# A change to a kernel

A Trainium2 kernel in raw Bass. Each change is traced through the code before it is run; then its result is given, and at the end why.

## The inputs

From the reference program:

~~~python
D_MODEL = 1024
BATCH = 1
SEQ = 256
DEPTH = 2
CHUNK = 64
Q_BLOCK = 128
N_A_LAYERS = DEPTH // 2
N_B_LAYERS = DEPTH - N_A_LAYERS
DIFF_HEADS = 8
DIFF_HEAD_DIM = D_MODEL // (2 * DIFF_HEADS)
DIFF_V_DIM = 2 * DIFF_HEAD_DIM
SB_HEADS = 16
SB_HEAD_DIM = D_MODEL // SB_HEADS
PEER_HEADS = 8
PEER_N_KEYS = 128
PEER_N_EXPERTS = PEER_N_KEYS * PEER_N_KEYS
PEER_TOPK = 16
PEER_QUERY_DIM = 128
PEER_HALF = PEER_QUERY_DIM // 2
PEER_TOKEN_BLOCK = 128
ROPE_THETA = 10000.0
LN_EPS = 1e-5
RMS_EPS = 1e-5
DEEPNORM_ALPHA = (2.0 * DEPTH) ** 0.25
DEEPNORM_BETA = (8.0 * DEPTH) ** -0.25
DEPTH_2 = 4
N_MIXERS = 3
D_FF = 4 * D_MODEL
RMS_EPS_2 = 1e-6
N_BUCKETS = 32
MAX_DISTANCE = 128
N_BIAS_HEADS = 16
A_HEADS = 16
A_HEAD_DIM = 64
IDX_HEADS = 8
IDX_DIM = 64
TOPK_MAX = 256
A_IN = A_HEADS * A_HEAD_DIM + 2 * A_HEAD_DIM + IDX_HEADS * IDX_DIM + IDX_DIM + IDX_HEADS
B_HEADS = 16
B_KV_HEADS = 4
B_HEAD_DIM = 64
WINDOW = 128
B_IN = (B_HEADS + 2 * B_KV_HEADS) * B_HEAD_DIM
def setup_inputs(seed=0):
    out = dict(first_inputs(seed))
    for name, value in second_inputs(seed + 1).items():
        if name != "x":
            out[name + "_2"] = value
    return out
def setup_inputs(seed=0):
    import zlib
    import numpy as np
    out = dict(_drawn_inputs(seed))
    spreads = {}
    factors = {'a_q_gain_2': 8.0,
     'a_k_gain_2': 8.0,
     'b_q_gain_2': 8.0,
     'b_k_gain_2': 8.0,
     'c_q_a_gain_2': 8.0,
     'c_kv_a_gain_2': 8.0,
     'c_q_gain_2': 8.0,
     'c_k_gain_2': 8.0}
    for name, (base, spread) in spreads.items():
        noise = np.random.default_rng([zlib.crc32(name.encode()), seed]).standard_normal(out[name].shape)
        drawn = base * np.exp(spread * noise) if base else spread * noise
        out[name] = __import__('jax').numpy.asarray(drawn.astype(out[name].dtype))
    for name, factor in factors.items():
        out[name] = (out[name] * factor).astype(out[name].dtype)
    return out
~~~

## The kernel

This version passes the check below. Parts that the changes do not touch are left out, as marked.

~~~python
import itertools
import math
from contextlib import ExitStack
import numpy as np
import concourse.bass as bass
from concourse import mybir
F32 = mybir.dt.float32
F32R = mybir.dt.float32r
U32 = mybir.dt.uint32
I32 = mybir.dt.int32
ALU = mybir.AluOpType
ACT = mybir.ActivationFunctionType
AX = mybir.AxisListType
P = 128
T = 256
NT = T // P
D = 1024
KB = D // P
BANK = 512
# ... lines 20 to 23 left out
HD = 64
HEADS = 16
DIFF_V = 128
PEER_HEADS, PEER_KEYS, TOPK, SEL = 8, 128, 16, 128
IDX_HEADS, K_SEL = 8, 64
KV_HEADS = 4
Q_RANK, KV_RANK, NOPE, ROPE, QK = 256, 128, 64, 32, 96
# ... lines 31 to 62 left out
DIAGONALS = 4
# ... lines 64 to 71 left out
STICK_TURN, PIECE_COLS = 8, 256
# ... lines 73 to 104 left out
        at, width = CONST_COLS[name]
# ... lines 106 to 137 left out
        self.sem, self.total = sem, 0
    def plan(self, n=1):
        before = self.total
# ... lines 141 to 144 left out
        self.bank, self.filled, self.freed, self.free = bank, filled, freed, freed - 1
# ... lines 146 to 153 left out
def build(nc, A, out):
    es = ExitStack()
    with es:
# ... lines 157 to 171 left out
        qT = heads_arena[:, 0:HEADS * T].rearrange("p (b t) -> p b t", t=T)
        kT = heads_arena[:, HEADS * T:2 * HEADS * T].rearrange("p (b t) -> p b t", t=T)
# ... lines 174 to 195 left out
        relus8 = scratch[:, 0:IDX_HEADS * T].rearrange("p (b k) -> p b k", b=IDX_HEADS)
# ... lines 197 to 209 left out
        sums = sb("sums", [P, 64])
# ... lines 211 to 251 left out
        psum = [es.enter_context(nc.psum_tensor(f"psum{b}", [P, BANK], F32)) for b in range(8)]
# ... lines 253 to 273 left out
        psum_filled = [sem(f"psum_filled{b}") for b in range(8)]
        psum_freed = [sem(f"psum_freed{b}") for b in range(8)]
# ... lines 276 to 314 left out
        relu_used = Counter(sem("relu_used"))
# ... lines 316 to 342 left out
        def group(bank, times=1, fill=True):
            g = Group(bank, fills[bank] + 1, frees[bank] + 1)
            fills[bank] += times if fill else 0
            frees[bank] += times
            return g
# ... lines 348 to 364 left out
        def in_weights(flat, n, slot, g):
            slot_uses[slot] += 1
            return halved_chunk(flat, n, weights[:, slot, :], weight_loaded[slot], 16 * slot_uses[slot], (psum_filled[g.bank], g.filled))
# ... lines 368 to 371 left out
        class Projection:
            def __init__(self, pieces, slot=None, by_tile=False):
                self.chunks, at, todo = [], 0, []
                for n, (src, rows, width) in enumerate(pieces):
                    c = chunk(src, rows, width, None if slot is None else slot + n)
                    self.chunks.append(c)
                    for c0 in range(0, width, BANK):
                        w = min(BANK, width - c0)
# ... lines 380 to 383 left out
                self.blocks = [block + (group(b % 8),) for b, block in enumerate(todo)]
                for c in self.chunks:
                    c.after = slot_release[c.slot]
                    g = [b for b in self.blocks if b[0] is c][-1][-1]
                    slot_release[c.slot] = (psum_filled[g.bank], g.filled)
# ... lines 389 to 391 left out
        class TileProjection:
# ... lines 393 to 396 left out
            def plan(self, t, *which):
                blocks = []
                for n in which:
                    c = self.chunks[n]
                    for c0 in range(0, c.width, BANK):
                        blocks.append((c, c0, self.at[n] + c0, min(BANK, c.width - c0), t, group(self.banks[self.turn % len(self.banks)])))
                        self.turn += 1
                    g = blocks[-1][-1]
                    slot_release[c.slot] = (psum_filled[g.bank], g.filled)
                return blocks
        class Turn:
            def __init__(self, parts, banks=tuple(range(8))):
                self.groups = [(srcs, dst, group(banks[n % len(banks)])) for n, (srcs, dst) in enumerate(parts)]
# ... lines 410 to 420 left out
        class Attention:
            def __init__(self, dv, n=NT * HEADS):
                self.dv, self.n = dv, n
                self.per = BANK // dv
# ... lines 425 to 427 left out
            def plan(self, first, last, paired=False):
                if paired:
                    for n in range(first // 2, last // 2):
                        g = group(n % 3)
# ... lines 432 to 434 left out
                else:
                    self.s += [group(u % 3) for u in range(first, last)]
                self.t += [group(3 + u % 3) for u in range(first, last)]
                self.v += [group(6 + g % 2, fill=False) for g in range(first // self.per, last // self.per)]
                return self
        half_uses, half_release = [0, 0], [None, None]
        class Piece:
            def __init__(self, src, n, bank, rows=KB):
# ... lines 443 to 447 left out
                self.group = group(bank)
                half_release[self.half] = (psum_filled[bank], self.group.filled)
# ... lines 450 to 457 left out
        class Second:
            def __init__(self):
# ... lines 460 to 465 left out
                for j in range(n):
                    self.s.append([group(2 + m) for m in range(2)])
                    self.turned.append(group(4 + j % 2))
                self.values = [group(6 + j % 2, fill=False) for j in range(n // 2)]
                self.o_turn = maps_turned(1, (4, 5))
                self.out = self.o_turn.done
                half_release[:] = [(psum_filled[self.block[-1].bank], self.block[-1].filled)] * 2
# ... lines 473 to 475 left out
                self.scores = [group(4 + b) for b in range(4)]
        class Stick:
            def __init__(self, t):
# ... lines 479 to 490 left out
                self.s = [group(4 + b % 2) for b in range(self.n)]
                self.later = [group((6, banks[1])[b % 2]) for b in range(self.n)]
                self.out = [group(7, fill=False) for _ in range(2)]
                first = len(self.pieces)
                self.o = [Piece(src, first + n, banks[n % 2]) for n, src in enumerate(column_pieces(A["w_o_b"][0], 0))]
                self.peer_turn = Turn(turn_tile(x, xT, t), banks)
                self.peer_q = [Piece(src, first + 4 + n, banks[n % 2]) for n, src in enumerate(column_pieces(A["peer_w_q"][1], 0))]
                self.scores = [group(4 + b) for b in range(4)]
            def heads(self, b):
                return range(4 * b, 4 * b + 4) if self.t == 0 else range(2 * b, 2 * b + 2)
# ... lines 501 to 507 stand in the diff
                downs = down.rearrange("(n p k c) -> n p k c", p=P, k=PIECE_FF // P, c=D)
                half = PIECES // 2
                self.order = [("up", 0), ("up", 1)]
                for n in range(half - 2):
                    self.order += [("up", n + 2), ("down", n)]
                self.order += [("down", half - 2), ("down", half - 1)]
                self.src = [ups[n] if kind == "up" else downs[n] for kind, n in self.order]
                self.first_after = [slot_release[n // 2] for n in range(SPLIT_SLOTS)]
                self.split_after = [None, None, slot_release[2], slot_release[3]]
                self.landed = [raw_landed[q % SPLIT_SLOTS].plan(16) + 16 for q in range(PIECES)]
                self.high0, self.low0, self.used0 = high_ready.plan(PIECES), low_ready.plan(PIECES), piece_used.plan(PIECES)
# ... lines 519 to 521 left out
                self.up = [[group(4 + n % 2 * 2 + b, fill=False) for b in range(2)] for n in range(half)]
                self.down = [[group(2 * t + c, fill=False) for c in range(2)] for t in range(NT)]
                self.down0 = down_done.plan(1)
                for n in range(2):
                    slot_release[n] = (low_ready.sem, self.low0 + PIECES)
                    slot_release[2 + n] = (piece_used.sem, self.used0 + PIECES)
# ... lines 528 to 531 left out
        def plan_mixed(w):
            return [group(2 * (w % NT) + half, fill=False) for half in range(2)]
# ... lines 534 to 542 left out
        def diff_block(t, n, bank):
            return (diff_chunks[n], 0, n * SLOT_COLS, SLOT_COLS, t, group(bank))
# ... lines 545 to 552 left out
        bias_row_group = group(7)
# ... lines 554 to 556 left out
        diff_out_blocks = [(c, 0, n * SLOT_COLS, SLOT_COLS, 0, group(1 + n)) for n, c in enumerate(diff_out_chunks)]
# ... lines 558 to 560 left out
        peer_chunks = [halved_chunk(A["peer_w_q"][0], 0, high_heads, high_heads_loaded, 32, (psum_filled[released.bank], released.filled)),
                       in_weights(A["peer_w_q"][0], 1, 3, later_blocks[3][-1])]
        peer_q = [group(6)]
        peer_scores = [group(0), group(1)]
        for n, bank in ((4, 2), (5, 3), (1, 4)):
            later_blocks[n] = diff_block(1, n, bank)
        peer_q.append(group(7))
        peer_scores += [group(5), group(6)]
# ... lines 569 to 594 left out
        class Layer:
# ... lines 596 to 608 left out
            def plan_selected(self):
# ... lines 610 to 621 left out
                def key_turn(t):
                    return Turn(turn_tile(y[:, :, (HEADS + 2) * HD:(HEADS + 2 + IDX_HEADS) * HD], qT[:, KB:KB + 4, :], t, blocks=4)
                                + turn_tile(kdup, kT, t, blocks=2), (6, 7))
# ... lines 625 to 632 left out
                q0 = Turn(turn_tile(y, qT, 0), (4, 5))
                self.in1[0] = p.plan(1, 0)
                self.key_turn, self.index = [k0, key_turn(1)], [index0, Index(1)]
                self.in1[1] = p.plan(1, 1)
                self.sel, self.mask0 = sel_ready.plan(NT), mask_ready.plan(NT * HEADS)
                self.plan_output(A["a_w_out"][self.i], (2, 3), q0, lambda: Turn(turn_tile(y, qT, 1), (4, 5)))
            def plan_window(self):
# ... lines 640 to 642 left out
                def head_turn(t):
                    return Turn(turn_tile(y, qT, t) + turn_tile(kdup, kT, t, blocks=KV_HEADS), (4, 5, 3))
# ... lines 645 to 654 left out
                self.sink0 = sink_asked.plan(NT * HEADS // (BANK // HD))
                sink_given.plan(NT * HEADS // (BANK // HD))
                self.plan_output(A["b_w_out"][self.i], (2, 3), turn0, lambda: head_turn(1))
            def plan_latent(self):
# ... lines 659 to 667 left out
                def head_turn(t):
                    return Turn(turn_tile(y, qT, t, blocks=HEADS, width=QK) + turn_tile(k96, kT, t, blocks=HEADS, width=QK),
# ... lines 670 to 704 left out
        def heads_of(kind):
            def half(h):
                return slice(HD * (h % 2), HD * (h % 2) + HD)
            if kind == "latent":
                return (lambda h, t: qT[0:QK, h, t * P:(t + 1) * P], lambda h, nk: kT[0:QK, h, 0:nk],
                        lambda h, b: latent_v[:, b, h * HD:(h + 1) * HD])
            q = lambda h, t: qT[half(h), h // 2, t * P:(t + 1) * P]
            if kind == "diff":
                return None, None, lambda h, b: y[:, b, 2 * D + h // 2 * DIFF_V:2 * D + (h // 2 + 1) * DIFF_V]
            if kind == "selected":
                return q, lambda h, nk: kT[half(h), 0, 0:nk], lambda h, b: y[:, b, D + HD:D + 2 * HD]
            if kind == "window":
                g = HEADS // KV_HEADS
                return (q, lambda h, nk: kT[half(h), h // g, 0:nk],
                        lambda h, b: y[:, b, D + (KV_HEADS + h // g) * HD:D + (KV_HEADS + h // g + 1) * HD])
            return (q, lambda h, nk: kT[half(h), h // 2, 0:nk], lambda h, b: y[:, b, D + h * HD:D + (h + 1) * HD])
        KINDS = ("selected", "window", "latent")
        def paired_keys(kind, h, nk):
            at = {"selected": 2, "window": h // (HEADS // KV_HEADS) * 2}[kind]
            return kT[:, at:at + 2, 0:nk]
        def pair_cols(u, nk):
            return slice(u % 2 * nk, u % 2 * nk + nk)
# ... lines 727 to 730 left out
        def _(sp):
# ... lines 732 to 797 left out
            sp.wait_ge(psum_filled[scored.bank], scored.filled)
# ... lines 799 to 832 left out
        def _(pe):
# ... lines 834 to 836 left out
            def copied(g):
                pe.wait_ge(psum_freed[g.bank], g.freed)
            def turns(turn, first=0, last=None):
                for srcs, dst, g in turn.groups[first:last]:
                    bank_free(g)
                    rows = dst.shape[0]
                    for j, src in enumerate(srcs):
                        n = src.shape[0]
                        mm = pe.transpose(psum[g.bank][0:rows, j * P:j * P + n], src, identity[0:n, 0:n])
                    mm.then_inc(psum_filled[g.bank], 1)
            def project(blocks, block0=0, turned=None, source=xT, in_parts=False, second_half=None):
                slot_chunk = None
                for n, (c, c0, _, w, t, g) in enumerate(blocks):
# ... lines 850 to 853 left out
                    for k in range(c.rows):
# ... lines 855 to 860 left out
                        mm = pe.matmul(psum[g.bank][:, 0:w], source[:, block0 + k, t * P:(t + 1) * P],
                                       c.columns(k, c0, w), start=(k == 0), stop=(k == c.rows - 1))
                    mm.then_inc(psum_filled[g.bank], 1)
            def query_chunk(c, g):
                pe.wait_ge(c.sem, c.loaded)
                bank_free(g)
                for j in range(SLOT_COLS // P):
                    for k in range(KB):
                        mm = pe.matmul(psum[g.bank][:, j * P:(j + 1) * P], c.columns(k, j * P, P),
                                       xT[:, k, 0:P], start=(k == 0), stop=(k == KB - 1))
                mm.then_inc(psum_filled[g.bank], 1)
# ... lines 872 to 878 left out
            def map_scores(g, t, h, nk):
                rows = slice(HD * (h % 2), HD * (h % 2) + HD)
                pe.matmul(psum[g.bank][:, 0:nk], diff_q[t][rows, h // 2, :], diff_k[rows, h // 2, 0:nk], start=True, stop=True)\
                    .then_inc(psum_filled[g.bank], 1)
            def attend(att, kind, first=0, last=NT * HEADS, turn=None):
                q, k, v = heads_of(kind)
                for i in range(first, last + 4):
                    if i < last:
                        h, t, nk = unit(i)
                        g = att.s[i]
                        if kind == "latent":
# ... lines 890 to 893 left out
                            pe.matmul(psum[g.bank][:, 0:nk], q(h, t), k(h, nk), start=True, stop=True)\
                                .then_inc(psum_filled[g.bank], 1)
# ... lines 896 to 898 left out
                        elif i % 2 == 0:
                            bank_free(g)
                            pe.matmul(psum[g.bank][:, 0:2 * nk], qT[:, h // 2, t * P:(t + 1) * P], paired_keys(kind, h, nk),
                                      start=True, stop=True).then_inc(psum_filled[g.bank], 1)
# ... lines 903 to 906 left out
                    if first <= i - 2 < last:
                        u = i - 2
                        h, t, nk = unit(u)
# ... lines 910 to 912 left out
                        for b in range(t + 1):
                            mm = pe.transpose(psum[g.bank][:, b * P:(b + 1) * P], probs[:, u % 3, b * P:(b + 1) * P], identity)
                        mm.then_inc(psum_filled[g.bank], 1)
                    if first <= i - 4 < last:
                        u = i - 4
                        h, t, nk = unit(u)
                        g = att.v[u // att.per]
                        copied(att.t[u])
                        if u % att.per == 0:
                            bank_free(g)
                        at = u % att.per * att.dv
                        for b in range(t + 1):
                            mm = pe.matmul(psum[g.bank][:, at:at + att.dv], probsT[:, u % 3, b * P:(b + 1) * P], v(h, b),
                                           start=(b == 0), stop=(b == t))
                        mm.then_inc(unit_done.sem, 1)
            def piece_loaded_to(c):
                pe.wait_ge(piece_loaded[c.half], c.loaded)
                bank_free(c.group)
                return psum[c.group.bank]
            def turned_piece(c, t):
                to = piece_loaded_to(c)
                for j in range(2):
                    for k in range(KB):
                        mm = pe.matmul(to[:, j * P:(j + 1) * P], c.view[:, k, j * P:(j + 1) * P], xT[:, k, t * P:(t + 1) * P],
                                       start=(k == 0), stop=(k == KB - 1))
                mm.then_inc(psum_filled[c.group.bank], 1)
            def piece(c, t):
                to = piece_loaded_to(c)
                for k in range(KB):
                    mm = pe.matmul(to[:, 0:PIECE_COLS], xT[:, k, t * P:(t + 1) * P], c.view[:, k, :], start=(k == 0), stop=(k == KB - 1))
                mm.then_inc(psum_filled[c.group.bank], 1)
            def stick_scores(s, b):
# ... lines 945 to 948 left out
                for j in range(2):
# ... lines 950 to 952 left out
                    mm = pe.matmul(psum[g.bank][:, j * T:(j + 1) * T], stick_kT[:, pair, keys * P:(keys + 1) * P], stick_q[s.t][:, pair, :, :],
                                   start=(s.t > 0 and j == 0), stop=(s.t > 0 or j == 1))
                mm.then_inc(psum_filled[g.bank], 1)
            def stick_later(s, b):
# ... lines 957 to 960 left out
                if s.t == 0:
                    mm = pe.matmul(psum[g.bank][:, :], later, w, start=True, stop=True)
                else:
                    pe.matmul(psum[g.bank][:, T:2 * T], later, w[:, T:2 * T], start=True, stop=True)
                    pe.matmul(psum[g.bank][:, 0:T], later, w[:, 0:T], start=True, stop=False)
                    mm = pe.matmul(psum[g.bank][:, 0:T], ones, w[:, T:2 * T], start=False, stop=True)
                mm.then_inc(psum_filled[g.bank], 1)
            def stick_values(s, b):
# ... lines 969 to 973 left out
                for n, h in enumerate(heads):
                    to = psum[g.bank][HD * (h % 2):HD * (h % 2) + HD, h // 2 % 4 * P:(h // 2 % 4 + 1) * P]
                    for keys in range(s.t + 1):
                        mm = pe.matmul(to, y[:, keys, 2 * D + h * HD:2 * D + (h + 1) * HD], e[:, n if s.t == 0 else 2 * keys + n, :],
                                       start=(keys == 0), stop=(keys == s.t))
                mm.then_inc(unit_done.sem, 1)
            def stick_step(s, pair):
# ... lines 981 to 984 left out
                if pair in STICK_PIECES:
                    n, kind = divmod(STICK_PIECES.index(pair), 3)
# ... lines 987 to 994 left out
                for j, first in enumerate(STICK_AT[t]):
                    both = (2 * j, 2 * j + 1)
                    if pair == first:
                        pe.wait_ge(zeroed.sem, s.zeroed0 + 2)
                        copied(s.q[(2 * j + 1 if t == 0 else j)].group)
# ... lines 1000 to 1004 left out
                    if pair == first + 6:
                        copied(s.v[(2 * j + 1 if t == 0 else j)].group)
                        for b in both:
                            stick_values(s, b)
            def late_step(s, pair):
# ... lines 1010 to 1022 left out
                if pair == QUERY_SCORES:
                    pe.wait_ge(keys_loaded, s.keys)
                    for c in s.peer_q:
                        copied(c.group)
                    scores_of(s.scores)
            def second_step(s, pair):
                c, _, _, w, t, g = s.block
                if pair < KB // 2:
                    if pair == 0:
                        bank_free(g)
                    for k in (2 * pair, 2 * pair + 1):
                        mm = pe.matmul(psum[g.bank][:, 0:w], xT[:, k, t * P:(t + 1) * P], c.columns(k, 0, w),
                                       start=(k == 0), stop=(k == KB - 1))
                    if pair == KB // 2 - 1:
                        mm.then_inc(psum_filled[g.bank], 1)
# ... lines 1038 to 1040 left out
                for j, first in enumerate(SECOND_AT):
# ... lines 1042 to 1049 left out
                    if pair == first + 2:
                        pe.wait_ge(probs_ready.sem, s.probs0 + 2 * j + 2)
                        bank_free(turned)
                        for m in range(2):
                            for b in range(NT):
                                mm = pe.transpose(psum[turned.bank][:, (2 * m + b) * P:(2 * m + b + 1) * P],
                                                  second_probs[2 * (j % 2) + m][:, b * P:(b + 1) * P], identity)
                        mm.then_inc(psum_filled[turned.bank], 1)
                    if pair == first + 4:
# ... lines 1059 to 1062 left out
                        for m in range(2):
                            at = (j % 2 * 2 + m) * DIFF_V
                            for b in range(NT):
                                mm = pe.matmul(psum[g.bank][:, at:at + DIFF_V], second_probsT[j % 2][:, 2 * m + b, :],
                                               y[:, b, 2 * D + j * DIFF_V:2 * D + (j + 1) * DIFF_V], start=(b == 0), stop=(b == NT - 1))
                        mm.then_inc(unit_done.sem, 1)
# ... lines 1069 to 1083 left out
            def scores_of(groups, head0=0):
                for b, g in enumerate(groups):
                    bank_free(g)
                    for j in range(4):
                        h, c = head0 + b // 2 * 4 + j, b % 2
                        mm = pe.matmul(psum[g.bank][:, j * P:(j + 1) * P], peer_qT[c * HD:(c + 1) * HD, h, :],
                                       keysT[c * HD:(c + 1) * HD, h, :], start=True, stop=True)
                    mm.then_inc(psum_filled[g.bank], 1)
            def mix(w, pair):
# ... lines 1093 to 1095 left out
                for k in (2 * pair, 2 * pair + 1):
# ... lines 1097 to 1099 left out
                    for half, g in enumerate(mixed[w]):
                        mm = pe.matmul(psum[g.bank][:, :], diagonal[:, n % DIAGONALS, :], row[:, D + half * BANK:D + (half + 1) * BANK],
                                       start=(k == 0), stop=(k == SEL - 1))
                    mm.then_inc(value_mixed.sem, 1)
            def early_input(l, pair):
                if pair == EARLY_TURN:
                    turn_normed(l.x_turn[0], l.normed0)
                if EARLY_CHUNK <= pair < EARLY_CHUNK + KB // 2:
# ... lines 1108 to 1113 left out
                    for k in (2 * (pair - EARLY_CHUNK), 2 * (pair - EARLY_CHUNK) + 1):
                        mm = pe.matmul(psum[g.bank][:, 0:w], xT[:, k, t * P:(t + 1) * P], c.view[:, k, c0:c0 + w],
                                       start=(k == 0), stop=(k == KB - 1))
                    if pair == EARLY_CHUNK + KB // 2 - 1:
                        mm.then_inc(psum_filled[g.bank], 1)
# ... lines 1119 to 1123 left out
                        elif w == WINDOWS - 1:
                            early_input(layers[0], pair)
                        else:
                            stick_step(stick[w - 1], pair)
                        if w < WINDOWS - 1:
                            late_step(late[w], pair)
                        mix(w, pair)
            def keep_clock(g, n):
                bank_free(g)
# ... lines 1133 to 1144 stand in the diff
                def piece_ready(q, i=0):
                    pe.wait_ge(low_ready.sem, i * 4 + (m.low0 + q + 1))
                def up(n, q, i=0):
                    piece_ready(q, i)
                    w = [m.piece("up", part) for part in split_piece[q % SPLIT_SLOTS]]
                    for b, g in enumerate(m.up[n]):
                        pe.wait_ge(psum_freed[g.bank], i + g.free)
                        for k in range(KB):
                            if n == 0 and b == 0 and k % 4 == 0:
# ... lines 1154 to 1156 left out
                            mm = pe.matmul(psum[g.bank][:, 0:T], w[1][:, k, b * P:(b + 1) * P], split_x[0][:, k, :],
                                           start=False, stop=(k == KB - 1))
                    mm.then_inc(piece_used.sem, 1)
# ... lines 1160 to 1168 left out
                def up_second(n, q):
                    w = [m.piece("up", part) for part in split_piece[q % SPLIT_SLOTS]]
                    for b, g in enumerate(m.up[n]):
                        for k in range(KB):
# ... lines 1173 to 1175 left out
                            mm = pe.matmul(psum[g.bank][:, 0:T], w[1][:, k, b * P:(b + 1) * P], split_x[0][:, k, :],
                                           start=False, stop=(k == KB - 1))
                    mm.then_inc(piece_used.sem, 1)
                def halves_of(g, t):
                    return psum[g.bank][:, 0:2 * T].rearrange("p (a t) -> p a t", a=2)[:, :, t * P:(t + 1) * P]
                def down_tile(n, q, t):
                    h, w = split_hidden[n % 2], [m.piece("down", part) for part in split_piece[q % SPLIT_SLOTS]]
                    first, last = n == 0, n == PIECES // 2 - 1
                    for half in range(2):
# ... lines 1185 to 1187 left out
                        for k in range(PIECE_FF // P):
                            for a, c in PARTS:
                                mm = pe.matmul(psum[g.bank][:, :], h[a][:, k, t * P:(t + 1) * P],
                                               w[c][:, k, half * BANK:(half + 1) * BANK],
                                               start=(first and k == 0 and (a, c) == PARTS[0]),
                                               stop=(last and k == PIECE_FF // P - 1 and (a, c) == PARTS[-1]))
                    return mm
# ... lines 1195 to 1221 left out
            def selected(l):
# ... lines 1223 to 1233 left out
                index_scores(l.index[0])
# ... lines 1235 to 1238 left out
                index_scores(l.index[1])
# ... lines 1240 to 1269 left out
            def attended_out(l, t):
                groups = l.att.v[t * HEADS // l.att.per:(t + 1) * HEADS // l.att.per]
# ... lines 1272 to 1310 left out
            pe.matmul(psum[bias_row_group.bank][0:HEADS, 0:384], rel_bias[0:N_BUCKETS, :],
                      const_at("bucket_of")[0:N_BUCKETS, :], start=True, stop=True)\
                .then_inc(psum_filled[bias_row_group.bank], 1)
# ... lines 1314 to 1331 left out
        def _(act):
            def filled(g):
                act.wait_ge(psum_filled[g.bank], g.filled)
            def turns(turn, scales=None, first=0, last=None):
                for n, (srcs, dst, g) in enumerate(turn.groups[first:last]):
# ... lines 1337 to 1339 left out
                    act.activation(dst, src, ACT.Copy, scale=scales[n] if scales else 1.0).then_inc(psum_freed[g.bank], 1)
# ... lines 1341 to 1349 left out
            def exps(att, sink0=None, first=0, last=NT * HEADS):
                for u in range(first, last):
                    h, t, nk = unit(u)
                    act.wait_ge(psum_freed[att.s[u].bank], att.s[u].freed)
                    if u >= 3:
                        act.wait_ge(psum_filled[att.t[u - 3].bank], att.t[u - 3].filled)
                    act.activation(probs[:, u % 3, 0:nk], neg_logits[:, u % 3, 0:nk], ACT.Exp, bias=neg_max[:, u:u + 1],
                                   scale=-1.0, accum_out=row_sum[:, u:u + 1]).then_inc(probs_ready.sem, 1)
# ... lines 1358 to 1367 left out
            def stick_exps_of_scores(s, batches):
# ... lines 1369 to 1376 left out
                for w in ws:
                    last = then(act.activation(w, w, ACT.Exp, scale=-1.0))
# ... lines 1379 to 1394 left out
            def stick_piece(s, n, kind):
                t, g = s.t, (s.k, s.q, s.v)[kind][n].group
# ... lines 1397 to 1401 left out
                elif kind == 1:
                    for r in range(2):
                        rows = slice(HD * r, HD * r + HD)
                        last = act.activation(stick_q[t][rows, 2 * n:2 * n + 2, r, :], pairs[rows, :, :], ACT.Copy, scale=HD ** -0.5)
# ... lines 1406 to 1408 left out
            def scores_of(groups, t, head0=0):
                for b, g in enumerate(groups):
                    filled(g)
                    at = (b % 2 * PEER_HEADS + head0 + b // 2 * 4) * PEER_KEYS
                    act.activation(scores[:, t, at:at + BANK], psum[g.bank][:, :], ACT.Copy)\
                        .then_inc(psum_freed[g.bank], 1)
            def stick_step(s, pair):
# ... lines 1416 to 1418 left out
                if pair - 1 in STICK_PIECES:
                    stick_piece(s, *divmod(STICK_PIECES.index(pair - 1), 3))
# ... lines 1421 to 1428 left out
                if pair in STICK_OUTPUTS[t]:
                    stick_outputs(s, STICK_OUTPUTS[t].index(pair))
            def late_step(s, pair):
# ... lines 1432 to 1435 left out
                if QUERY_PIECES < pair <= QUERY_PIECES + 4:
                    n = pair - QUERY_PIECES - 1
                    g = s.peer_q[n].group
# ... lines 1439 to 1443 left out
            def second_step(s, pair):
# ... lines 1445 to 1448 left out
                for j, first in enumerate(SECOND_AT):
                    if pair == first + 2:
                        for m, g in enumerate(s.s[j]):
                            u, part = HEADS + 2 * j + m, second_probs[2 * (j % 2) + m]
                            act.wait_ge(psum_freed[g.bank], g.freed)
                            act.activation(part, part, ACT.Exp, bias=neg_max[:, u:u + 1], scale=-1.0,
# ... lines 1455 to 1459 left out
            def gate(w, h):
                e = slice(h * TOPK, (h + 1) * TOPK)
# ... lines 1462 to 1467 left out
            def diagonals(i):
                act.wait_ge(weights_ready.sem, i + 1)
                for n in (2 * i, 2 * i + 1):
# ... lines 1471 to 1473 left out
                    act.activation(diagonal[:, n % DIAGONALS, :], identity, ACT.Copy, scale=weight[:, k:k + 1])\
# ... lines 1475 to 1502 left out
            def experts():
                for w in range(WINDOWS):
                    for pair in range(PAIRS_IN_TILE):
# ... lines 1506 to 1517 left out
                        if w <= NT:
                            late_step(late[w], pair)
                        if pair % PAIRS == ROUTE_AT[-1] and h + 2 < PEER_HEADS:
                            gate(w, h + 2)
                        if w <= NT and pair in GATE_NEXT:
                            gate(w + 1, GATE_NEXT.index(pair))
                diagonals(WINDOWS * PAIRS_IN_TILE - 1)
            def squares(t, to):
                act.activation(to, x[:, t, :], ACT.Square, accum_out=sums[:, t:t + 1])\
# ... lines 1527 to 1538 stand in the diff
                if q >= SPLIT_SLOTS:
                    act.wait_ge(piece_used.sem, i * 4 + (m.used0 + q - SPLIT_SLOTS + 1))
                elif m.split_after[q]:
                    act.wait_ge(*m.split_after[q])
                act.activation(split_piece[n][0][:, :], raw_piece[n], ACT.Copy).then_inc(high_ready.sem, 1)
            def split_input(l, t):
                for j, (_, dst, g) in enumerate(l.mlp_turn[t].groups):
                    act.wait_ge(psum_freed[g.bank], g.freed)
                    act.activation(split_x[0][:, 4 * j:4 * j + 4, t * P:(t + 1) * P], dst, ACT.Copy).then_inc(x_high.sem, 1)
            def mlp(l):
                m = l.mlp
                def hidden_high_part(n, i=0):
                    act.wait_ge(piece_used.sem, i * 4 + (m.used0 + (2 * n - 1 if n > 1 else n + 1)))
# ... lines 1552 to 1556 left out
                    if n >= 2:
                        act.wait_ge(piece_used.sem, i * 4 + (m.used0 + 2 * n))
# ... lines 1559 to 1574 left out
            def keys_apart(part, t, at, pairs):
                srcs, _, g = part
                filled(g)
                here = slice(t * P, (t + 1) * P)
                heads = psum[g.bank][:, 0:P * pairs].rearrange("p (b t) -> p b t", t=P)
                to = kT[:, at:at + 2 * pairs, here].rearrange("p (b r) t -> p b r t", r=2)
                if len(srcs) > pairs:
                    act.activation(kT[:, 1, here], psum[g.bank][:, P:2 * P], ACT.Copy)
                for r in range(2):
                    half = slice(HD * r, HD * r + HD)
# ... lines 1585 to 1600 left out
            act.activation(scratch[0:HEADS, 0:384], psum[bias_row_group.bank][0:HEADS, 0:384], ACT.Copy, scale=HD ** 0.5)\
# ... lines 1602 to 1604 left out
            def selected(l):
# ... lines 1606 to 1616 left out
                relus(l.index[0])
# ... lines 1618 to 1621 left out
                relus(l.index[1])
# ... lines 1623 to 1646 left out
            def latent(l):
# ... lines 1648 to 1651 left out
                def queries_squared(t):
                    for b in l.q_blocks[t]:
                        act.wait_ge(psum_freed[b[-1].bank], b[-1].freed)
                    act.activation(qT[:, :, t * P:t * P + QK], y[:, t, 0:HEADS * QK].rearrange("p (h d) -> p h d", d=QK),
# ... lines 1656 to 1665 left out
                def keys_squared(t):
# ... lines 1667 to 1669 left out
                    act.activation(kT[:, :, t * P:t * P + QK], k96[:, t, :].rearrange("p (h d) -> p h d", d=QK),
# ... lines 1671 to 1725 left out
        def _(dve):
# ... lines 1727 to 1737 left out
            def filled(g):
                dve.wait_ge(psum_filled[g.bank], g.filled)
            def copied(g):
                dve.wait_ge(psum_freed[g.bank], g.freed)
# ... lines 1742 to 1771 left out
            def attend(att, kind, mask0=None, sink0=None, first=0, last=NT * HEADS, between=None):
                scale = QK ** -0.5 if kind == "latent" else HD ** -0.5
                for i in range(first, last + 5):
                    if between:
                        between(i - first)
                    if i < last:
                        h, t, nk = unit(i)
# ... lines 1779 to 1788 left out
                        dve.tensor_tensor_reduce(out=neg_logits[:, i % 3, 0:nk], in0=psum[att.s[i].bank][:, cols], in1=mask,
                                                 scale=-scale, scalar=least, op0=ALU.add, op1=ALU.min,
# ... lines 1791 to 1795 left out
                    if first <= i - 2 < last:
                        u = i - 2
                        _, _, nk = unit(u)
# ... lines 1799 to 1801 left out
                        dve.tensor_copy(probsT[:, u % 3, 0:nk], psum[att.t[u].bank][:, 0:nk]).then_inc(psum_freed[att.t[u].bank], 1)
                    u = i - 5
                    if u >= first and (u + 1) % att.per == 0:
# ... lines 1805 to 1814 left out
                        dve.tensor_tensor(to[:, t, at:at + BANK].rearrange("p (n d) -> p n d", d=att.dv),
                                          psum[g.bank][:, :].rearrange("p (n d) -> p n d", d=att.dv),
                                          each(rstd[:, 0:att.per], att.dv), ALU.mult).then_inc(psum_freed[g.bank], 1)
# ... lines 1818 to 1824 left out
            def layer_norm(k, t):
                dve.wait_ge(ln_loaded, 32 * (LN_LOAD_OF[LN_RUNS.index((k, t))] + 1))
# ... lines 1827 to 1838 left out
            def route(w, h):
# ... lines 1840 to 1864 left out
                best = slice(h * TOPK, (h + 1) * TOPK)
# ... lines 1866 to 1884 left out
            def shares(w, h):
                e = slice(h * TOPK, (h + 1) * TOPK)
# ... lines 1887 to 1901 left out
            def add_mixed(w):
                dve.wait_ge(value_mixed.sem, (w + 1) * SEL)
                for half, g in enumerate(mixed[w]):
                    part = x[:, w % NT, half * BANK:(half + 1) * BANK]
# ... lines 1906 to 1936 left out
            def late_step(s, pair):
                t = s.t
                if STICK_OUT < pair <= STICK_OUT + 4:
                    n = pair - STICK_OUT - 1
                    g, part = s.o[n].group, x[:, t, n * PIECE_COLS:(n + 1) * PIECE_COLS]
# ... lines 1942 to 1993 left out
            def second_step(s, pair):
# ... lines 1995 to 2001 left out
                for j, first in enumerate(SECOND_AT):
                    turned, probsT = s.turned[j], second_probsT[j % 2]
                    if pair == first + 2:
                        if j >= 2:
                            filled(s.turned[j - 2])
                        for m, g in enumerate(s.s[j]):
                            u = HEADS + 2 * j + m
                            filled(g)
                            dve.tensor_tensor_reduce(out=second_probs[2 * (j % 2) + m], in0=psum[g.bank][:, 0:T],
                                                     in1=chunk_mask[:, s.t, :], scale=-(HD ** -0.5), scalar=3e38, op0=ALU.add, op1=ALU.min,
# ... lines 2012 to 2017 left out
                    if pair == first + 6 and j % 2 == 1:
                        g, sums_of = s.values[j // 2], slice(HEADS + 2 * j - 2, HEADS + 2 * j + 2)
# ... lines 2020 to 2025 left out
            def experts():
# ... lines 2027 to 2046 left out
                for w in range(WINDOWS):
                    for pair in range(PAIRS_IN_TILE):
# ... lines 2049 to 2079 left out
                        elif w < WINDOWS - 1:
                            if pair == ROUTE_NEXT[0]:
                                steps = routes(w + 1)
                            if pair in ROUTE_NEXT:
                                next(steps, None)
                            if pair in SHARES_NEXT:
                                shares(w + 1, SHARES_NEXT.index(pair))
                weigh(WINDOWS * PAIRS_IN_TILE - 1)
                add_mixed(WINDOWS - 1)
                whole(layer_norm(3, 1))
            def normed_input(l, n, root):
                norm_asked(l, n)
# ... lines 2092 to 2099 stand in the diff
                        dve.tensor_scalar(s, relus8[:, h, 0:nk], w, None, ALU.mult).then_inc(relu_used.sem, 1)
                    else:
                        dve.scalar_tensor_tensor(s, relus8[:, h, 0:nk], w, s, ALU.mult, ALU.add).then_inc(relu_used.sem, 1)
                    dve.wait_ge(relu_used.sem, index.used0 + h + 1)
            def select(t):
                row, mask = sel_mask[:, t, 0:(t + 1) * P], causal_mask[:, t, 0:(t + 1) * P]
                then(dve.tensor_tensor(row, row, mask, ALU.add))
                for _ in range(K_SEL // 8):
                    then(dve.max(top8[:, t, :], row))
                    then(dve.match_replace(row, top8[:, t, :], row, TAKEN))
# ... lines 2110 to 2117 left out
            def selected_keys(l, t):
# ... lines 2119 to 2121 left out
                then(dve.tensor_scalar(w_idx[:, t, :], y[:, t, A_IN - IDX_HEADS:A_IN], IDX_HEADS ** -0.5, None, ALU.mult))
                gains = [(0, small_at(name)[:, i:i + HD]) for name in ("a_k_gain", "a_q_gain")]
                normalise(y[:, t:t + 1, D:D + HD], 1, HD, l.root[f"k{t}"], gains, RMS_EPS_2, sq_at(t, 1, HD))
                for n, at in enumerate((D, (HEADS + 2 + IDX_HEADS) * HD)):
# ... lines 2126 to 2161 left out
            def latents(l, t):
                copied((l.in0 if t == 0 else l.in1)[-1][-1])
                lat = o[:, t, 0:Q_RANK + KV_RANK]
                sq = heads_arena[:, t * BANK:t * BANK + Q_RANK + KV_RANK]
# ... lines 2166 to 2176 left out
            def latent_heads(l, t, part, done=None):
                rows, to = (y[:, t, 0:HEADS * QK], qT) if part == "q" else (k96[:, t, :], kT)
# ... lines 2179 to 2196 left out
            def split_input(l, t):
                for j, (_, dst, g) in enumerate(l.mlp_turn[t].groups):
                    dve.wait_ge(x_high.sem, l.mlp.x_high0 + 2 * t + j + 1)
                    here = (slice(None), slice(4 * j, 4 * j + 4), slice(t * P, (t + 1) * P))
# ... lines 2201 to 2230 left out
            def mlp_to_x(l, t):
# ... lines 2232 to 2234 left out
                else:
                    dve.wait_ge(piece_used.sem, m.used0 + PIECES)
                for half, g in enumerate(m.down[t]):
                    part = x[:, t, half * BANK:(half + 1) * BANK]
# ... lines 2239 to 2245 left out
            l2 = scratch[:, ROPE_COLS + BANK:ROPE_COLS + BANK + 2 * HD].rearrange("p (a d) -> p a d", a=2)
# ... lines 2247 to 2262 left out
            def selected(l):
# ... lines 2264 to 2266 left out
                index_sum(l.index[0])
                select(0)
                index_sum(l.index[1])
# ... lines 2270 to 2278 left out
            def latent(l):
# ... lines 2280 to 2284 left out
                heads_asked(qT[:, :, P:P + QK], l.q_squared[1], HEADS)
                heads_asked(kT[:, :, P:P + QK], l.k_squared[1], 2 * HEADS)
# ... lines 2287 to 2318 left out
        def _(pool):
            def gathers(w):
                rows = A["peer_uv"].rearrange("l e d -> (l e) d")
                for k in range(SEL):
# ... lines 2323 to 2327 left out
                    elif n in ring_free:
                        pool.wait_ge(psum_filled[ring_free[n].bank], ring_free[n].filled)
# ... lines 2330 to 2338 left out
            def unit_masks(l, t, before):
                for u in range(t * HEADS, (t + 1) * HEADS):
                    h, _, nk = unit(u)
# ... lines 2342 to 2345 left out
                    pool.tensor_tensor(masks[:, u % MASKS, 0:nk], bias8[:, h, T - nk:T], other, ALU.add).then_inc(mask_ready.sem, 1)
# ... lines 2347 to 2371 left out
            for l in layers:
                if l.kind == 2:
                    pool.wait_ge(heads_rooted.sem, l.rooted + 1)
                    latent_heads(y, qT, 1, rstd[:, HEADS:2 * HEADS], NOPE, small_at("c_q_gain"), second_rotated.sem)
                    pool.wait_ge(heads_rooted.sem, l.rooted + 2)
                    latent_heads(k96, kT, 1, rstd[:, 2 * HEADS:3 * HEADS], 0, small_at("c_k_gain"), second_rotated.sem)
# ... lines 2378 to 2432 left out
~~~

## The check

Each version is built for the chip and then run in the instruction-level simulator with its race detector on. The run must end, and the outputs must be finite and agree with the reference within bounds. A version can fail by a data race, a semaphore race, a deadlock, NaN or inf, wrong values, a read of memory that it has not written, or a refusal by the build. The simulator fills memory that was never written with NaN and refuses most reads of bytes that still belong to an earlier tile. The race detector takes semaphore waits and drains, with what follows from them, as order. Queue order serves between TensorE's matmuls and transposes, except in the row-tile case below; on another engine it does not order a compute instruction's write after an earlier compute instruction's read, whatever the distance. It also counts as data races, when nothing orders them, two engines on one PSUM bank and 32-partition quadrant, reads included; two matmuls from different row tiles of one tiling mode into one bank and quadrant; and two Pool instructions in which different Q7 cores both read or both write the same 16 partitions, the cores being counted from each operand's start partition. A wait on an engine's compute instruction covers its earlier compute instructions. Most reads of SBUF or PSUM bytes last written under another tensor's name are refused, padding included.

## Change 1, to the kernel above

~~~diff
--- before.py
+++ after.py
@@ -501,7 +501,12 @@
         class Index:
             def __init__(self, t):
                 self.t, self.used0 = t, relu_used.plan(IDX_HEADS)
-                self.s = [group(4 + (u + 2) % 4) for u in range(IDX_HEADS)]
+                self.per = BANK // ((t + 1) * P)
+                self.s = [group(4 + (n + 2) % 4) for n in range(IDX_HEADS // self.per)]
+            def first_head(self, n):
+                return n // 2 * 2 * self.per + n % 2
+            def pack(self, h):
+                return self.s[h // (2 * self.per) * 2 + h % 2]
         class Mlp:
             def __init__(self, up, down):
                 ups = [src for src, _, _ in chunks_laid_out(up, FF, PIECE_FF)]
@@ -1133,12 +1138,15 @@
                 for _ in range(n):
                     pe.matmul(psum[g.bank][:, :], identity, const[:, 0:BANK], start=True, stop=True)
             def index_scores(index):
-                t = index.t
-                for h, g in enumerate(index.s):
-                    half = slice(HD * (h % 2), HD * (h % 2) + HD)
+                t, nk = index.t, (index.t + 1) * P
+                for n, g in enumerate(index.s):
                     bank_free(g)
-                    pe.matmul(psum[g.bank][:, 0:(t + 1) * P], qT[half, KB + h // 2, t * P:(t + 1) * P],
-                              kT[half, 1, 0:(t + 1) * P], start=True, stop=True).then_inc(psum_filled[g.bank], 1)
+                    for j in range(index.per):
+                        h = index.first_head(n) + 2 * j
+                        half = slice(HD * (h % 2), HD * (h % 2) + HD)
+                        mm = pe.matmul(psum[g.bank][:, j * nk:(j + 1) * nk], qT[half, KB + h // 2, t * P:(t + 1) * P],
+                                       kT[half, 1, 0:nk], start=True, stop=True)
+                    mm.then_inc(psum_filled[g.bank], 1)
             PARTS = ((0, 0), (0, 1), (1, 0))
             def mlp(l):
                 m = l.mlp
@@ -1527,12 +1535,14 @@
                     .then_inc(squares_summed.sem, 1)
             def relus(index):
                 nk = (index.t + 1) * P
-                for h, g in enumerate(index.s):
+                for n, g in enumerate(index.s):
+                    first = index.first_head(n)
+                    last = first + 2 * index.per - 1
                     filled(g)
                     if index.t > 0:
-                        act.wait_ge(relu_used.sem, index.used0 - IDX_HEADS + h + 1)
-                    act.activation(relus8[:, h, 0:nk], psum[g.bank][:, 0:nk], ACT.Relu, scale=HD ** -0.5)\
-                        .then_inc(psum_freed[g.bank], 1)
+                        act.wait_ge(relu_used.sem, index.used0 - IDX_HEADS + last)
+                    act.activation(relus8[:, first:last:2, 0:nk], psum[g.bank][:, :].rearrange("p (b k) -> p b k", k=nk), ACT.Relu,
+                                   scale=HD ** -0.5).then_inc(psum_freed[g.bank], 1)
             def high_part(m, q, i=0):
                 n = q % SPLIT_SLOTS
                 act.wait_ge(raw_landed[n].sem, i * 16 + m.landed[q])
@@ -2092,8 +2102,8 @@
                 norm_given(l, n, root, o[:, n % NT, 0:D])
             def index_sum(index):
                 t, nk = index.t, (index.t + 1) * P
-                for h, g in enumerate(index.s):
-                    copied(g)
+                for h in range(IDX_HEADS):
+                    copied(index.pack(h))
                     s = sel_mask[:, t, 0:nk]
                     w = w_idx[:, t, h:h + 1]
                     if h == 0:
~~~

### Trace

**1. Hunks in order.**
- `Index.__init__`: `per = BANK // ((t+1)*P)`. `self.s` shrinks from 8 groups to `IDX_HEADS // per`, on banks `4 + (n+2) % 4`. `first_head` and `pack` are new.
- `index_scores` (PE): several heads' scores go into one bank at columns `j*nk`, with one `psum_filled` increment per bank.
- `relus` (ACT): one activation per bank, writing `relus8[:, first:last:2, 0:nk]`. The `relu_used` wait becomes `used0 - 8 + last`, with one `psum_freed` increment per bank.
- `index_sum` (DVE): loops over 8 heads and waits `copied(index.pack(h))`.

**2. Head and bank tables.**
For t=0, nk=128 and per=4, so there are two groups, on banks 6 and 7. `first_head(0)=0` gives heads 0,2,4,6, and `first_head(1)=1` gives 1,3,5,7.
For t=1, nk=256 and per=2, so there are four groups, on banks 6,7,4,5. `first_head` gives 0,1,4,5, so the heads are {0,2}, {1,3}, {4,6}, {5,7}.
`pack` at t=0 is `h//8*2 + h%2`: even heads take s[0], odd heads s[1]. At t=1 it is `h//4*2 + h%2`: heads 0 and 2 take s[0], 1 and 3 s[1], 4 and 6 s[2], 5 and 7 s[3]. All sixteen entries agree with the producer.

**3. Do the matmuls sharing a bank break the PSUM rules?**
Widths are 4*128 = 512 and 2*256 = 512 fp32, exactly one 2 KiB bank. No matmul crosses the bank end, since the last column range is 384:512 or 256:512.
Each matmul has `start=True, stop=True`. The Trainium skill's PSUM page says such a start clears the written bits of the whole bank over the quadrants touched, but not the data. No head accumulates over a second matmul, so a cleared bit costs nothing.

**4. Do two row tiles meet in one bank?**
Operands sit on partitions 0-63 or 64-127 by `h % 2`, and two row tiles in one bank and quadrant would count as a conflict. Heads in a group are `first + 2*j`, so parity is constant: bank 6 gets rows 0-63 only and bank 7 rows 64-127 only. At t=1, banks 6 and 4 are even, 7 and 5 odd. The step of two in `h = self.first_head(n) + 2*j` closes this.

**5. Filled and freed counts.**
`group` adds one fill and one free per call. `mm.then_inc(psum_filled[g.bank], 1)` stands after the inner loop, so one increment follows the group's last matmul. Matmuls complete in program order, so it covers the earlier ones. ACT's single activation gives one freed increment. Groups and increments therefore match: 2 and 2 for t=0, 4 and 4 for t=1.
Banks 4 and 5 lose two uses each at t=0, and 6 and 7 lose one each. At t=1 every bank drops from two uses to one. Since `Group` stores running totals, later groups shift with them. Removing uses keeps the relative order of the remaining uses on each bank.

**6. Does ACT read only written columns?**
The input is the entire bank, viewed as (4,128) or (2,256). Step 3 shows all 512 columns written. The output slices are 0:7:2 and 1:8:2 for t=0 (four heads each), then 0:3:2, 1:4:2, 4:7:2 and 5:8:2 for t=1 (two heads each). Every stop is at most 8, the size of that dimension. Shapes agree: [128,4,128] and [128,2,256]. The partition comes from dim 0; later dims step within the row, legal for a ScalarE write to SBUF. Block j of the bank holds head `first + 2j`, the same as slice element j.

**7. Overwrite of `relus8` at t=1.**
Let U be index 0's `used0`; index 1 has U+8, as both are planned with 8. ACT waits U+last, with last = 3, 4, 7, 8. DVE raises `relu_used` to U+h+1 after head h. Group 0 overwrites heads 0 and 2 and needs U+3. Group 1 needs head 3, U+4. Group 2 needs head 6, U+7. Group 3 needs head 7, U+8. Each wait equals the highest head's count. The same chain orders ACT's second writes after its first, because DVE's read had waited for those.

**8. DVE's reads after ACT's writes.**
For t=0, h=0 waits bank 6's freed count and h=1 waits bank 7's; heads 2 to 7 repeat those values. For t=1, h=4 waits bank 4 and h=5 bank 5. ACT's increment is on the activation that wrote the head, so the data is in place. While DVE reads head 0, ACT may write 1 and 3, 4 and 6, or 5 and 7 (t=1) or 1,3,5,7 (t=0), which are disjoint from it.

**9. Can the wider first write at t=0 meet an old reader of `scratch`?**
ACT now writes head 6 after only the first fill, where the old code waited through later fills and so through bank 4 and 5 frees. The removed PE waits are those `bank_free` calls. The index keys come from DVE's `kdup` rows turned and copied into `kT` before any score, so DVE work up to that point is covered for head 0, which the old code also wrote that early. Later columns of `scratch` are covered if their readers precede the same point. The lines that would show another reader are left out, and no printed line shows one ordered only by banks 4 or 5.

**10. Do the first matmuls read `qT` too early?**
Group 0 now reads blocks KB to KB+3 at once. `turn_tile(..., blocks=4)` puts the query blocks in the key turn, and `kT[:, 1]` is copied by ACT. The wait between turn and scores is in left-out lines of `selected`; old `index_scores` had no wait of its own for either operand except the bank's, and its head 0 already needed both turn parts. With four blocks to a turn group, the query blocks would arrive together.

**11. Cycle check.**
PE's t=1 scores need four banks once each, so PE no longer waits on t=1 relus within `index_scores`. ACT's t=1 relus wait on DVE's `index_sum(l.index[0])`, which precedes `select(0)` and `index_sum(l.index[1])`. That sum waits on ACT's t=0 relus, earlier in ACT's queue, and on its own `relu_used` counts. No cycle appears.
PE may now run further ahead, but later uses of these banks still wait for ACT's freed counts.

**12. Weighing.**
No fault follows from the printed lines. The riskiest access is ACT's strided overwrite of `relus8` at t=1; `act.wait_ge(relu_used.sem, index.used0 - IDX_HEADS + last)` closes it with the exact count. The remaining doubt lies in unprinted `scratch` users and unprinted uses of `index.s`. The forecast is a pass.

Verdict before the run: it passes the check (chance of passing: 88 in 100).

### Result

The version passed the check. It also gave the right result on a Trainium2 chip.

## Why change 1 passed

A near version failed with a data race:

~~~text
PsumBankConflict: PSUM bank conflict (core 0): PE WRITE(psum6) and the earlier PE WRITE(psum6) both use PSUM bank 6, partitions 0-31, and nothing orders them: the earlier instruction is PE instruction #2283 and engine PE is only synchronized with PE instructions through #2274. PSUM collision: two Tensor Engine matmuls from different row tiles (stationary operands at SBUF partitions 0 and 64, tiling mode 64x128) write the same PSUM bank quadrant (partitions 0-127 and 0-127) without ordering. The PE array runs different row tiles of one tiling mode concurrently; on trn2 this is NRT error 1004 (PSUM_COLLISION) at 4 or more fp32 columns per matmul and silently wrong sums at 1-2 columns.
[cut]
~~~

From that version to this one:

~~~diff
--- before.py
+++ after.py
@@ -504,4 +504,8 @@
                 self.per = BANK // ((t + 1) * P)
                 self.s = [group(4 + (n + 2) % 4) for n in range(IDX_HEADS // self.per)]
+            def first_head(self, n):
+                return n // 2 * 2 * self.per + n % 2
+            def pack(self, h):
+                return self.s[h // (2 * self.per) * 2 + h % 2]
         class Mlp:
             def __init__(self, up, down):
@@ -1139,5 +1143,5 @@
                     bank_free(g)
                     for j in range(index.per):
-                        h = n * index.per + j
+                        h = index.first_head(n) + 2 * j
                         half = slice(HD * (h % 2), HD * (h % 2) + HD)
                         mm = pe.matmul(psum[g.bank][:, j * nk:(j + 1) * nk], qT[half, KB + h // 2, t * P:(t + 1) * P],
@@ -1533,9 +1537,10 @@
                 nk = (index.t + 1) * P
                 for n, g in enumerate(index.s):
-                    first, last = n * index.per, (n + 1) * index.per
+                    first = index.first_head(n)
+                    last = first + 2 * index.per - 1
                     filled(g)
                     if index.t > 0:
                         act.wait_ge(relu_used.sem, index.used0 - IDX_HEADS + last)
-                    act.activation(relus8[:, first:last, 0:nk], psum[g.bank][:, :].rearrange("p (b k) -> p b k", k=nk), ACT.Relu,
+                    act.activation(relus8[:, first:last:2, 0:nk], psum[g.bank][:, :].rearrange("p (b k) -> p b k", k=nk), ACT.Relu,
                                    scale=HD ** -0.5).then_inc(psum_freed[g.bank], 1)
             def high_part(m, q, i=0):
@@ -2099,6 +2104,5 @@
                 t, nk = index.t, (index.t + 1) * P
                 for h in range(IDX_HEADS):
-                    if h % index.per == 0:
-                        copied(index.s[h // index.per])
+                    copied(index.pack(h))
                     s = sel_mask[:, t, 0:nk]
                     w = w_idx[:, t, h:h + 1]
~~~

The place where this packing could most easily break is the parity of the heads that share a bank. Each head's operands sit at `half = slice(HD * (h % 2), HD * (h % 2) + HD)`, so even heads run on rows 0-63 and odd heads on rows 64-127, two row tiles. The line that keeps it right is `h = index.first_head(n) + 2 * j`: with `n // 2 * 2 * self.per + n % 2`, a bank takes heads 0,2,4,6 or 1,3,5,7 at t=0, and {0,2}, {1,3}, {4,6}, {5,7} at t=1, one parity each.

The near version had `h = n * index.per + j`, so its first group on bank 6 took heads 0,1,2,3 at t=0 and heads 0,1 at t=1. Its message names PE writes to `psum6`, stationary operands "at SBUF partitions 0 and 64, tiling mode 64x128": an even and an odd head in one bank, which the repair's head map no longer allows. The rule is in the message and on the Trainium skill's PSUM page: different row tiles of one tiling mode may not write one bank and quadrant unordered; here disjoint columns did not help. `relus` and `index_sum` follow the same head map through `first:last:2` and `index.pack(h)`.

The trace in hindsight. The forecast was right. Step 4 decided it: parity is constant within each bank, which is what the near version lacked.

Step 4 misquotes one line: "The step of two in `h = self.first_head(n) + 2*j`" should read `h = index.first_head(n) + 2 * j`.

Step 5's counts hold: the old code used each of the four banks twice at each t, so at t=0 banks 4 and 5 lose two uses and banks 6 and 7 one, and at t=1 every bank drops from two uses to one.

Steps 9 and 10 rested on left-out lines (other `scratch` users, the waits in `selected`); the pass settles both for the simulator, and the chip run gave the right result.

To carry over. When several matmuls are packed into one PSUM bank, check the start partition of each one's operands: heads whose operands alternate between partitions 0 and 64 are different row tiles, and in one tiling mode only such heads of one parity may write one bank and quadrant without ordering.
